# A change to a kernel

A Trainium2 kernel in raw Bass. Each change is traced through the code before it is run; then its result is given, and at the end why.

## The inputs

From the reference program:

~~~python
D_MODEL = 1024
BATCH = 1
SEQ = 128
DEPTH = 1
DEC_BATCH = 1
DEC_SEQ = 512
PAST_LEN = 128
GRID_W = 64
EPS = 1e-6
MLA_HEADS = 8
MLA_NOPE = 64
MLA_ROPE = 32
MLA_V = 64
Q_LORA = 256
KV_LORA = 128
ROPE_BASE = 10000.0
ATTN_BLOCK = 128
RET_HEADS = 4
RET_DK = 128
RET_DV = 128
RET_CHUNK = 64
MIX_A = MLA_HEADS * MLA_V
MIX_B = RET_HEADS * RET_DV
IN_SIZES = (Q_LORA, KV_LORA, MLA_ROPE, RET_HEADS * RET_DK, RET_HEADS * RET_DK, MIX_B, MIX_B, D_MODEL, D_MODEL)
D_IN = Q_LORA + KV_LORA + MLA_ROPE + 2 * RET_HEADS * RET_DK + 2 * MIX_B + 2 * D_MODEL
PEER_HEADS = 8
PEER_DQ = 256
N_KEYS = 128
N_EXPERTS = N_KEYS * N_KEYS
PEER_TOPK = 16
PEER_BLOCK = 128
kernel_name = 'hybrid_mla_retention_peer_diffusion_step'
~~~

The reference program's inputs, by name, type and shape:

~~~text
x_prompt: float32 [1, 128, 1024]
x_sample: float32 [1, 512, 1024]
c: float32 [1, 1024]
cache_ckv: float32 [1, 1, 128, 128]
cache_krope: float32 [1, 1, 128, 32]
state_ret_fwd: float32 [1, 1, 4, 128, 128]
state_ret_bwd: float32 [1, 1, 4, 128, 128]
c_ctx: float32 [1024]
w_mod: float32 [1, 1024, 6144]
b_mod: float32 [1, 6144]
norm_mix: float32 [1, 1024]
norm_ffn: float32 [1, 1024]
norm_final: float32 [1024]
w_in: float32 [1, 1024, 4512]
q_norm: float32 [1, 256]
kv_norm: float32 [1, 128]
w_uq: float32 [1, 256, 768]
w_ukv: float32 [1, 128, 1024]
ret_logit_fwd: float32 [1, 4]
ret_logit_bwd: float32 [1, 4]
ret_gn: float32 [1, 512]
w_up_a: float32 [1, 512, 1024]
w_up_b: float32 [1, 512, 1024]
w_o: float32 [1, 1024, 1024]
peer_wq: float32 [1, 1024, 2048]
peer_keys1: float32 [1, 8, 128, 128]
peer_keys2: float32 [1, 8, 128, 128]
peer_u: float32 [1, 16384, 1024]
peer_v: float32 [1, 16384, 1024]
~~~

## The kernel

This version passes the check below. Parts that the changes do not touch are left out, as marked.

~~~python
from contextlib import ExitStack
import numpy as np
import concourse.bass as bass
from concourse import mybir
F32 = mybir.dt.float32
U32 = mybir.dt.uint32
F16 = mybir.dt.float16
BF16 = mybir.dt.bfloat16
ACT = mybir.ActivationFunctionType
ALU = mybir.AluOpType
AX = mybir.AxisListType
P = 128
# ... lines 13 to 21 left out
HEADS, NOPE, ROPE, VD = 8, 64, 32, 64
# ... lines 23 to 28 left out
NK = 128
# ... lines 30 to 32 left out
M_CQ, M_CKV, M_KR, M_RQ, M_RK, M_RV, M_RG, M_GATE, M_END = 0, 2, 3, 4, 8, 12, 16, 20, 36
# ... lines 34 to 71 left out
def build(nc, a, outs):
# ... lines 73 to 78 left out
    with ExitStack() as top:
# ... lines 80 to 94 left out
        Q_UP, Q_U = M_END // 4, M_END // 4 + KC
# ... lines 96 to 111 left out
        class Linear:
# ... lines 113 to 145 left out
            def pairs(q, g):
                if not isinstance(q, int) or q >= Q_U:
                    return {}
                sl, first = (4 * q + 2 * g, {2: PRE_IN}) if q < Q_UP else (4 * (q - Q_UP) + 2 * g, {0: PRE_AT[0], 1: PRE_AT[1]})
                return {k: sl + 2 - n for k, n in first.items() if sl >= n}
            @staticmethod
            def scales(q):
                return {Q_UP: (1, 2), Q_UP + 1: (1, 2), Q_UP + 2: (3,), Q_UP + 3: (3,)}.get(q, (0,)) if isinstance(q, int) else (0,)
# ... lines 154 to 165 left out
            def square(self, act, q, b):
                n = self.turn(q, b)
                act.wait_ge(self.sem("loaded", b), 16 * n + 16)
                act.wait_ge(self.sem("total", b // 2), n)
                act.wait_ge(self.sem("square", (b + 3) % 4), n + 1 if b else n)
                nc.scalar.activation(self.junk[:], self.raw[b][:], ACT.Square, accum_out=self.ssq[:, self.col(b)]
                                     ).then_inc(self.sem("square", b), 1)
            def total(self, pe, q, g):
                n, early = self.turn(q, 2 * g), self.pairs(q, g)
                w = 2 + 2 * len(early)
                pe.wait_ge(self.sem("square", 2 * g), n + 1)
                pe.wait_ge(self.sem("square", 2 * g + 1), n + 1)
# ... lines 178 to 260 left out
            def act_slab(self, act, q, b, left=2):
                if (to := self.ahead(q, b, 3, left)):
                    self.head(act, *to)
                if (to := self.ahead(q, b, 5, left)):
                    self.square(act, *to)
# ... lines 266 to 282 left out
        class Second:
# ... lines 284 to 322 left out
            def load_v(self, sp, i, gp, c_):
                sp.dma_start(self.v_raw[gp][:, c_, :], a["v"][:, ((2 * i + gp) * VG + c_) * D:((2 * i + gp) * VG + c_ + 1) * D]
                             ).then_inc(s(f"vp_ld_vc{gp}"), 16)
# ... lines 326 to 406 left out
        lin = Linear(hidden, "lin", a["w_all"])
        C_MIX, C_FFN, C_QN, C_KVN, C_GN, C_LOG = 0, 8, 16, 18, 19, 23
        with ExitStack() as mixer:
# ... lines 410 to 500 left out
            with ExitStack() as keep:
# ... lines 502 to 512 left out
                with ExitStack() as c1:
# ... lines 514 to 608 left out
                    def _(act):
# ... lines 610 to 617 left out
                        for b in (0, 1):
                            lin.square(act, 0, b)
                        for b in (0, 1):
                            lin.head(act, 0, b)
                        for b in (2, 3):
                            lin.square(act, 0, b)
                        lin.head(act, 0, 2)
                        norm_act(act, "n1", 0, 0, None)
                        lin.square(act, 1, 0)
# ... lines 627 to 660 left out
                        def pre_square(sl):
                            if (p := pre_slab(sl)) is not None:
                                act.wait_ge(s(f"pre_raw_ld2{p % PRAW}"), 16 * (p // PRAW) + 16)
                                act.wait_ge(lin.sem("square", sl % 4), sl // 4 + 1)
# ... lines 665 to 923 left out
                with ExitStack() as c2:
                    W = NLAT + 384
                    CTX, UNITS = 2, 2 + HEADS
# ... lines 927 to 950 left out
                    halfmax = flat_p[:, W:W + 8 * UNITS].rearrange("p (u k) -> p u k", k=8)
                    rowmax = flat_p[:, W + 8 * UNITS:W + 12 * UNITS].rearrange("p (u k) -> p u k", k=4)
# ... lines 953 to 967 left out
                    def slots(body):
                        for u in range(CTX, UNITS):
# ... lines 970 to 978 left out
                    def _(sp):
# ... lines 980 to 986 left out
                        for b in range(4):
                            sp.wait_ge(s("ret_masked"), NT * b + NT)
                            lin.load(sp, Q_UP, b)
                        sp.wait_ge(s("st_state"), 32)
                    @block.scalar
                    def _(act):
# ... lines 993 to 1000 left out
                        def exponent(u, k=0):
                            i = key_at(u, k)
                            act.wait_ge(s("s_mm"), i + 1)
                            if i >= 4:
                                act.wait_ge(s("a_mm"), i - 3)
                            nc.scalar.activation(p_t[i % 4][:], pa[i % 2][:], ACT.Exp, scale=ATT_SCALE
                                                 ).then_inc(s("exp"), 1)
                        def take(u):
                            p, g = u // 2, u % 2
                            act.wait_ge(s("a_mm"), done(u))
                            if p >= 2:
                                act.wait_ge(s("att_lo"), p - 1)
                            mine, other = slice(VD * g, VD * g + VD), slice(VD * (1 - g), VD * (1 - g) + VD)
                            nc.scalar.activation(den[p % 2][mine, :], po[other, :], ACT.Copy).then_inc(s("po_read"), 1)
                            nc.scalar.activation(ov[p % 2][mine, :], po[mine, :], ACT.Copy).then_inc(s("po_read"), 1)
                        def high(p):
                            act.wait_ge(s("att_t"), p + 1)
                            nc.scalar.activation(out_of(h_hi, p), pair_of(ov[p % 2], p), ACT.Copy).then_inc(s("att_hi"), 1)
                        def decays(h):
                            for g in (0, 1):
                                if h:
                                    act.wait_ge(s("dmat"), h)
                                nc.scalar.activation(dec[g], rel[g], ACT.Exp, scale=lg[:, RH * g + h:RH * g + h + 1]
                                                     ).then_inc(s("dec"), 1)
                        def query_decays(h):
                            for g in (0, 1):
                                if h:
                                    act.wait_ge(s("ret_st"), h)
                                nc.scalar.activation(qdec[g][:], steps[g][:, :], ACT.Exp,
                                                     scale=lg[:, RH * g + h:RH * g + h + 1]).then_inc(s("qexp"), 1)
                        for h in range(RH):
                            nc.scalar.activation(proj[:, M_RG + h, :], proj[:, M_RG + h, :], ACT.Silu).then_inc(s("silu_g"), 1)
                        act.wait_ge(s("lg_abs"), 1)
                        nc.scalar.activation(lgw[:, 1, :], lgw[:, 0, :], ACT.Exp, scale=-1.0).then_inc(s("lg_exp"), 1)
                        negate(0)
                        negate(1)
                        exponent(0)
                        exponent(1)
                        negate(2)
                        act.wait_ge(s("kst_mul"), 1)
                        nc.scalar.activation(ksteps[:], ksteps[:], ACT.Exp).then_inc(s("kst_exp"), 1)
                        act.wait_ge(s("lg_done"), 1)
                        act.wait_ge(s("ret_ld"), 16 * 9)
                        decays(0)
                        take(0)
                        def body(u, k, i):
                            if k == 0:
                                take(u - 1)
                                exponent(u, 0)
                                exponent(u, 1)
                            if k < 3:
                                exponent(u, k + 2)
                            if k == 2 and u + 1 < UNITS:
                                negate(u + 1)
                            if u == CTX and k < 3:
                                decays(k + 1)
                            if i % NT == NT - 2 and i < PIECES - 2:
                                query_decays((i + 2) // NT)
                            h = u - CTX - 3
                            if k == 4 and 0 <= h < RH:
                                act.wait_ge(s("centred"), h + 1)
                                nc.scalar.activation(t, y_t[:, h, :], ACT.Square).then_inc(s("gn_sq"), 1)
                            h = u - CTX - 4
                            if k == 1 and 0 <= h < RH:
                                act.wait_ge(s("gn_vared"), h + 1)
                                nc.scalar.activation(root, var, ACT.Abs_reciprocal_sqrt).then_inc(s("gn_root"), 1)
                            if u == UNITS - 1 and k == 2:
                                act.wait_ge(s("ret_av"), PIECES)
                                act.wait_ge(s("ret_st"), RH)
                                lin.head(act, Q_UP, 0)
                            if u == UNITS - 1 and k == 3:
                                take(u)
                            if k == 3 and 0 <= h < RH:
                                act.wait_ge(s("ret_scaled"), 1)
                                act.wait_ge(s("ret_out"), h + 1)
                                nc.scalar.activation(h_hi[:, RH + h, :], y_t[:, h, :], ACT.Copy, scale=hscale[:, 2:3]
                                                     ).then_inc(s("ret_hi"), 1)
                            if u == CTX + 1 and k < RH:
                                act.wait_ge(s("silu_g"), k + 1)
                                nc.scalar.activation(h_lo[:, RH + k, :].bitcast(BF16), proj[:, M_RG + k, :], ACT.Square,
# ... lines 1081 to 1088 stand in the diff
                    def _(dve):
                        link = Chain(dve, s("dve2"))
                        V = nc.vector
                        x = cols[:, C_LOG:C_LOG + 8]
                        def maximum(u, part=0):
                            i = max_at(u, part)
                            dve.wait_ge(s("m_mm"), i + 1)
                            if u < CTX:
                                V.tensor_reduce(rowmax[:, u, :], pm[i % 2][:, :].rearrange("p (i n) -> p i n", i=4),
                                                AX.X, ALU.max).then_inc(s("m_read"), 1)
                            else:
                                V.tensor_reduce(halfmax[:, u, part:part + 1], pm[i % 2][:, 0:NH2], AX.X, ALU.max
                                                ).then_inc(s("m_read"), 1)
                        def both_halves(u):
                            dve.wait_ge(s("m_read"), max_at(u, 7) + 1)
                            V.tensor_reduce(rowmax[:, u, :], halfmax[:, u, :].rearrange("p (q h) -> p q h", h=2),
                                            AX.X, ALU.max).then_inc(s("maxed"), 1)
                        def invert(p, half):
                            dve.wait_ge(s("po_read"), 4 * p + 4)
                            cs = slice(256 * half, 256 * half + 256)
                            V.reciprocal(den[p % 2][:, cs], den[p % 2][:, cs]).then_inc(s("inverted"), 1)
                        def normalise(p):
                            dve.wait_ge(s("inverted"), 2 * p + 2)
                            V.scalar_tensor_tensor(out=ov[p % 2][:], in0=ov[p % 2][:], scalar=hscale[:, 1:2], in1=den[p % 2][:],
                                                   op0=ALU.mult, op1=ALU.mult).then_inc(s("att_t"), 1)
                        def low(p):
                            dve.wait_ge(s("att_hi"), p + 1)
                            V.tensor_tensor(out_of(h_lo, p), pair_of(ov[p % 2], p), out_of(h_hi, p), ALU.subtract
                                            ).then_inc(s("att_lo"), 1)
                        def turned(k):
                            dve.wait_ge(s("turned3"), k + 1)
                            dst = rv_tok[:, k, :] if k < NT else rk_tok
                            V.tensor_copy(dst, (rs, ry)[k % 2][:, :]).then_inc(s("turned3_read"), 1)
                        def decay_matrix(h):
                            dve.wait_ge(s("dec"), 2 * h + 2)
                            link(V.tensor_tensor(dec[0], dec[0], msk[0], ALU.mult))
                            link(V.tensor_tensor(dec[1], dec[1], msk[1], ALU.mult))
                            V.tensor_tensor(dmat[h][:], dec[0], dec[1], ALU.add).then_inc(s("dmat"), 1)
                        def query_decays(h):
                            dve.wait_ge(s("qexp"), 2 * h + 2)
                            for g in (0, 1):
                                V.tensor_tensor(qdec[g][:], qdec[g][:], proj[:, M_RQ + h, NCTX:N], ALU.mult
                                                ).then_inc(s("qdec"), 1)
                        def ret_low(h):
                            dve.wait_ge(s("ret_hi"), h + 1)
                            V.scalar_tensor_tensor(out=h_lo[:, RH + h, :], in0=y_t[:, h, :], scalar=hscale[:, 2:3],
                                                   in1=h_hi[:, RH + h, :], op0=ALU.mult, op1=ALU.subtract
                                                   ).then_inc(s("ret_lo"), 1)
                        def mask(i):
                            h, j = i // NT, i % NT
                            if j == 0:
                                dve.wait_ge(s("dmat"), h + 1)
                            dve.wait_ge(s("ret_sc"), i + 1)
                            if i >= 2:
                                dve.wait_ge(s("ret_av"), i - 1)
                            n, c0 = (NCTX, 384) if j == 0 else (NLAT, 384 - P * (j - 1))
                            V.scalar_tensor_tensor(out=scm[i % 2][:, 0:n], in0=rs[:, 0:n], scalar=RET_SCALE,
                                                   in1=dmat[h][:, c0:c0 + n], op0=ALU.mult, op1=ALU.mult
                                                   ).then_inc(s("ret_masked"), 1)
                        link(V.tensor_scalar(lgw[:, 0, :], x, -1.0, None, ALU.mult))
                        V.tensor_tensor(lgw[:, 0, :], lgw[:, 0, :], x, ALU.max).then_inc(s("lg_abs"), 1)
                        maximum(0)
                        maximum(1)
                        for k in range(5):
                            turned(k)
                        for part in range(4):
                            maximum(2, part)
                        turned(5)
                        for part in range(4, 8):
                            maximum(2, part)
                        both_halves(2)
                        dve.wait_ge(s("att_total"), 1)
                        act_scale(dve, link, 1, pr[:, 400:400 + NALL // P], "att_scaled")
                        maximum(3, 0)
                        maximum(3, 1)
                        dve.wait_ge(s("lg_exp"), 1)
                        link(V.tensor_scalar(lgw[:, 2, :], lgw[:, 1, :], 2.0, None, ALU.add))
                        link(V.reciprocal(lgw[:, 3, :], lgw[:, 2, :]))
                        link(V.tensor_tensor(lgw[:, 4, :], lgw[:, 1, :], lgw[:, 3, :], ALU.mult))
                        link(V.tensor_tensor(lgw[:, 5, :], lgw[:, 4, :], lgw[:, 4, :], ALU.mult))
# ... lines 1169 to 1195 left out
                        def body(u, k, i):
# ... lines 1197 to 1203 left out
                            if u + 2 < UNITS and k < 4:
# ... lines 1205 to 1262 left out
                            if u == UNITS - 1 and k in (0, 3):
                                lin.scale(dve, Q_UP, k // 3)
                        slots(body)
                        last = UNITS // 2 - 1
# ... lines 1267 to 1270 left out
                        dve.wait_ge(s("a_mm"), key_at(UNITS))
                        lin.rest(dve, Q_UP, 0)
                        low(last)
                    @block.tensor
                    def _(pe):
# ... lines 1276 to 1402 left out
                        def body(u, k, i):
# ... lines 1404 to 1412 left out
                            if k == 1 and 0 <= h < RH:
                                pe.wait_ge(s("gn_sq"), h + 1)
                                pe.wait_ge(s("m_read"), max_at(u + 2, 2) if u + 2 < UNITS else max_at(UNITS))
                                mean_of(t, "gn_var")
                                pe.wait_ge(s("gn_vared"), h + 1)
                            if u + 2 < UNITS and k < 4:
                                maximum(u + 2, 2 * k)
                                maximum(u + 2, 2 * k + 1)
                            if k == 2 and u + 1 < UNITS:
# ... lines 1422 to 1429 left out
                            if k == 4 and 0 <= h < RH:
                                pe.wait_ge(s("y_lat"), h + 1)
                                pe.wait_ge(s("y_ctx"), h + 1)
                                pe.wait_ge(s("m_read"), max_at(min(u + 2, UNITS - 1), 7) + 1)
# ... lines 1434 to 1437 left out
                            if u == UNITS - 1 and k in (0, 2):
                                if k == 0:
                                    pe.wait_ge(s("qrow"), UNITS)
                                lin.total(pe, Q_UP, k // 2)
# ... lines 1442 to 1446 left out
            with ExitStack() as c4:
# ... lines 1448 to 1469 left out
                def slabs_in(slab):
                    for sl in range(LAST):
                        slab(sl, Q_UP + sl // 4, sl % 4, 1 if sl >= LAST - 4 else 2)
                @block.sync
                def _(sp):
# ... lines 1475 to 1485 left out
                    for m in range(KC):
                        for g in (0, 1):
                            sp.dma_start(gates[g][m], gates_d[m + KC * g]).then_inc(s(f"gate_ld{m}"), 16)
                        lin.load(sp, Q_UP + 1 + m // 4, m % 4)
# ... lines 1490 to 1494 left out
                    for sl in range(4 + KC, LAST + 4):
                        lin.load(sp, Q_UP + sl // 4, sl % 4)
# ... lines 1497 to 1518 left out
                def _(act):
# ... lines 1520 to 1526 left out
                    def pre_head(sl):
                        for n in (0, 1):
                            if (p := pre_slab(sl, n)) is not None:
                                act.wait_ge(lin.sem("scaled", sl % 4 // 2), Q_UP + 1 + sl // 4)
# ... lines 1531 to 1537 left out
                    for b in (1, 2):
                        lin.head(act, Q_UP, b)
                    lin.square(act, Q_UP + 1, 0)
# ... lines 1541 to 1552 left out
                    def slab(sl, q, b, left):
                        if UP < sl <= WO:
                            m = sl - 1
                            act.wait_ge(lin.sem("evac", m % 4), Q_UP + 1 + m // 4)
# ... lines 1557 to 1559 left out
                        if WO < sl <= WQ:
                            m = sl - 1
                            act.wait_ge(lin.sem("evac", m % 4), Q_UP + 1 + m // 4)
# ... lines 1563 to 1574 left out
                def _(dve):
                    link = Chain(dve, s("dve4"))
                    lin.inverse(dve, Q_UP, 0)
                    for b in (1, 2):
                        lin.rest(dve, Q_UP, b)
# ... lines 1580 to 1588 left out
                    def slab(sl, q, b, left):
# ... lines 1590 to 1612 left out
                        if sl < WO:
                            for g, what in enumerate(("first", "product")):
                                dve.wait_ge(lin.sem(what, b), q + 1 - (Q_UP if g == 0 else 0))
# ... lines 1616 to 1705 left out
        second = Second(hidden)
# ... lines 1707 to 1715 left out
        with ExitStack() as c5:
# ... lines 1717 to 1728 left out
            assert all((x < FULL or y < SHORT) for x in range(TOPK) for y in range(TOPK) if (x + 1) * (y + 1) <= TOPK)
            cand = sb(c5, "cand", [P, NCAND])
            cand2 = sb(c5, "cand2", [P, NCAND])
            cval = sb(c5, "cval", [P, PH, TOPK])
            cidx = sb(c5, "cidx", [P, PH, TOPK], U32)
            part = sb(c5, "part", [P, 2, PICKS], U32)
            partf = sb(c5, "partf", [P, 3, PICKS])
            part_t = sb(c5, "part_t", [P, 2, PICKS], F16)
            eq, iota_a = (second.places[:, n * TOPK * PICKS:(n + 1) * TOPK * PICKS].rearrange("p (a j) -> p a j", a=TOPK)
                          for n in (0, 1))
            pick = sb(c5, "pick", [P, 3, PICKS])
            red = sb(c5, "red", [P, 2, PH])
            hold = sb(c5, "hold", [P, 8])
            pick_t = sb(c5, "pick_t", [P, 4, P], F16)
            iota_r = sb(c5, "iota_r", [P, NK])
            iota_x = sb(c5, "iota_x", [P, NK, QB], F16)
            slots = [second.onehots[:, n, :].rearrange("p (g k n) -> p g k n", g=2, k=NK) for n in range(9)]
            o1, o2 = slots[0:3], [slots[3 + 2 * b:5 + 2 * b] for b in range(3)]
            stage = [second.region[:, b * NK * WB:(b + 1) * NK * WB].rearrange("p (k n) -> p k n", k=NK) for b in (0, 1)]
            ga = [activated[:, b * NLAT:(b + 1) * NLAT] for b in range(4)]
            o1_t = [sb(c5, f"oh_turned{b}", [P, 2, QB, NK], F16) for b in range(3)]
            h_tok = sb(c5, "h_tok", [P, D])
            ident_h = sb(c5, "ident_h", [P, P], F16)
            dots = sb(c5, "dots", [P, PICKS])
            dot_junk = sb(c5, "dot_junk", [P, D], BF16)
            banks = [pb(c5, f"u_ps{b}", [P, 1, 512]) for b in (0, 1)]
            ps_p = pb(c5, "ps_p", [P, 3, P])
            ps_w = [pb(c5, f"ps_w{b}", [P, QB, NK]) for b in (0, 1)]
            ps_tot = pb(c5, "u_tot", [P, 4])
            ps_h = pb(c5, "ps_h", [P, 2, 512])
            lin.parts = [slice(NCTX, N)]
            second.total_ps = ps_h[:, 0, 0:4].rearrange("p (g n) -> p g n", g=2)
            lin.ps, lin.total_ps = banks, [ps_tot[:, 0:2], ps_tot[:, 2:4]]
            ROUTE_OPS = 16 * 5 + PH * 7
            iota_f = eq[:, :, :].rearrange("p a j -> p (a j)").bitcast(F32)[:, 0:NK * QB]
            def at(t, m):
                return Q_U + LEAD // 4 + (SEG // 4) * t + m // 4, m % 4
            block = c5.enter_context(nc.Block())
            @block.gpsimd
            def _(pool):
                pool.wait_ge(s("rows0"), 1)
                pool.wait_ge(s("lin_sc_st0"), 48)
                for j in range(PICKS):
                    if j >= NG:
                        pool.wait_ge(s("dot"), j - NG + 1)
                    nc.gpsimd.indirect_dma_start(
                        out=row[j % NG][:], out_offset=None, in_=a["u_rows"],
                        in_offset=bass.IndirectOffsetOnAxis(ap=rows0[:, j:j + 1], axis=0)).then_inc(s(f"ld_urow{j % NG}"), 16)
                for j in range(NG):
                    pool.wait_ge(s("dot"), PICKS - NG + j + 1)
                    second_row(j)
            @block.sync
            def _(sp):
                sp.dma_start(iota_r[:], a["iota_r"]).then_inc(s("ld_iota"), 16)
                sp.dma_start(iota_f, a["iota_x"]).then_inc(s("ld_iota"), 16)
                sp.dma_start(sc[:, :, :].rearrange("p m k -> p (m k)"), scores_d[0]).then_inc(s("ld_sc"), 16)
                def quad(q):
                    for b in range(4):
                        lin.load(sp, q, b)
                lin.load(sp, Q_U + 1, 3)
                run(sp, Q_U + 2, Q_U + LEAD // 8, quad)
                def scores(r):
                    sp.wait_ge(s("routed"), ROUTE_OPS * r)
                    sp.dma_start(sc[:, :, :].rearrange("p m k -> p (m k)"),
                                 scores_d[bass.ds(r, 1)].rearrange("o p m -> p (o m)")).then_inc(s("ld_sc"), 16)
                quad(Q_U + LEAD // 8)
                scores(1)
                run(sp, Q_U + LEAD // 8 + 1, Q_U + LEAD // 4, quad)
                def tile(t, more):
                    for m in range(SEG):
                        q, b = at(t, m)
                        if not lin.pre(q, b):
                            lin.load(sp, q, b)
                        if lin.pre(q - 1, b):
                            lin.load_pre(sp, q - 1, b)
                        if m == PLAIN + 3 and more:
                            if t == NTD - 2:
                                sp.wait_ge(s("lin_sc_st0"), 48)
                            scores(t + 2)
                for t in range(NTD):
# ... lines 1809 to 1818 stand in the diff
                                sp.wait_ge(s(f"gates_mm{half}"), NBATCH * NTD)
                        second.load_v(sp, 0, 1, m - (NK - 6))
                    if m == NK - 2:
                        sp.wait_ge(s("wgt_st1"), 16 * PIECES * NTD)
                        for b in range(4):
                            sp.wait_ge(s(f"vp_act_st{b}"), 16)
                        second.load_a(sp, 0, 0)
                sp.wait_ge(s("routed"), ROUTE_OPS * NT)
                sp.wait_ge(s("picked"), 2 * NT)
                for b in range(4):
                    sp.wait_ge(s(f"vp_act_st{b}"), 32)
                second.load_a(sp, 0, 1)
            @block.scalar
            def _(act):
                def turn_onehot(t, k):
                    act.wait_ge(s("oh1"), NBATCH * t + k + 1)
                    nc.scalar.activation(o1_t[k % 3][:], o1[k % 3].rearrange("p g k n -> p g n k"), ACT.Copy
                                         ).then_inc(s("oh1_turned"), 1)
                def column(q, b, left=2, batch=None):
                    lin.act_slab(act, q, b, left)
                    if (to := lin.ahead(q, b, 3, left)):
                        lin.inverse_act(act, *to)
                    if batch:
                        turn_onehot(*batch)
                    lin.wait_out(act, q, b)
                    act.wait_ge(s(f"vp_act_st{b}"), 16 * (q - Q_U))
                    n = 4 * (q - QA) + b
                    nc.scalar.activation(ga[b][:], lin.ps[b % 2][:, 0, :], ACT.Gelu_apprx_tanh,
                                         scale=lin.pre_inv[:, n:n + 1] if lin.pre(q, b) else lin.out_inv[:, 0, b:b + 1]
                                         ).then_inc(lin.sem("evac", b), 1)
                    act.wait_ge(lin.sem("evac", b), q + 1)
                    act.dma_start(act_d[bass.ds(4 * (q - Q_U) + b, 1)].rearrange("o p m -> p (o m)"), ga[b][:]
                                  ).then_inc(s(f"vp_act_st{b}"), 16)
                def quad(q):
                    for b in range(4):
                        column(q, b)
                nc.scalar.activation(lin.pre_inv[:], lin.pre_inv[:], ACT.Copy, scale=hinv[:, 0:1]).then_inc(s("pre_inverse"), 1)
                lin.square(act, Q_U + 1, 0)
                for b in range(3):
                    lin.inverse_act(act, Q_U, b)
                act.wait_ge(s("pre_inverse"), 1)
                run(act, Q_U, Q_U + LEAD // 8, quad)
                act.wait_ge(s("softmax_in"), 1)
                nc.scalar.activation(pick[:, 2, :], pick[:, 2, :], ACT.Exp).then_inc(s("softmax_exp"), 1)
                for half in (0, 1):
                    act.wait_ge(s("h_turned"), 1)
                    nc.scalar.activation(h_tok[:, half * 512:half * 512 + 512], ps_h[:, half, :], ACT.Copy).then_inc(s("h_tok"), 1)
                run(act, Q_U + LEAD // 8, QA - 2, quad)
                quad(QA - 2)
                quad(QA - 1)
                def evict(t, k):
                    blk = k // (NBATCH // 2)
                    if k % (NBATCH // 2) == 0:
                        act.wait_ge(s(f"wgt_st{blk}"), 16 * PIECES * t)
                    for half in (0, 1):
                        n0 = (k % (NBATCH // 2)) * OB + half * QB
                        act.wait_ge(s(f"gates_mm{half}"), NBATCH * t + k + 1)
                        nc.scalar.activation(stage[blk][:, :, n0:n0 + QB],
                                             ps_w[half][:, :, :].rearrange("p n k -> p k n"), ACT.Copy,
                                             scale=1.0 / GATE_UP).then_inc(s(f"gates_read{half}"), 1)
                def store_piece(t, blk, n, pieces):
                    if n == 0:
                        for half in (0, 1):
                            act.wait_ge(s(f"gates_read{half}"), NBATCH * t + (blk + 1) * (NBATCH // 2))
                    w = NK // pieces
                    act.dma_start(wgt_d[:, 2 * t + blk, n * w * WB:(n + 1) * w * WB],
                                  stage[blk][:, n * w:(n + 1) * w, :].rearrange("p k n -> p (k n)")
                                  ).then_inc(s(f"wgt_st{blk}"), 16)
                def tile(t):
                    for m in range(SEG):
                        if m == PLAIN - 1:
                            act.wait_ge(s("softmax_in"), t + 2)
                            nc.scalar.activation(pick[:, 2, :], pick[:, 2, :], ACT.Exp).then_inc(s("softmax_exp"), 1)
                        column(*at(t, m), batch=(t, m - PLAIN) if m >= PLAIN else None)
                        if t and m == 0:
                            evict(t - 1, NBATCH - 1)
                        if m > PLAIN:
                            evict(t, m - PLAIN - 1)
                        if t and m < PIECES:
                            store_piece(t - 1, 1, m, PIECES)
# ... lines 1899 to 2498 left out
~~~

## The check

Each version is built for the chip and then run in the instruction-level simulator with its race detector on. The run must end, and the outputs must be finite and agree with the reference within bounds. A version can fail by a data race, a semaphore race, a deadlock, NaN or inf, wrong values, a read of memory that it has not written, or a refusal by the build. The simulator fills memory that was never written with NaN and refuses most reads of bytes that still belong to an earlier tile.

## Change 1, to the kernel above

~~~diff
--- before.py
+++ after.py
@@ -1081,8 +1081,10 @@
                                                      accum_out=hsum[:, 2, k:k + 1]).then_inc(s("ret_gsq"), 1)
                             if k == 1 and u % 2:
                                 high(u // 2 - 1)
-                            if u == UNITS - 2 and k < 4:
-                                lin.square(act, Q_UP, k)
+                            if u == UNITS - 3 and k:
+                                lin.square(act, Q_UP, k - 1)
+                            if u == UNITS - 2 and k == 0:
+                                lin.square(act, Q_UP, 3)
                         slots(body)
                         high(UNITS // 2 - 1)
                     @block.vector
@@ -1809,10 +1811,10 @@
                     tile(t, t < NTD - 1)
                 for m in range(NK - TAIL, NK):
                     lin.load(sp, Q_U + m // 4, m % 4)
-                    if NK - 11 <= m < NK - 7:
-                        if m == NK - 11:
+                    if NK - 8 <= m < NK - 4:
+                        if m == NK - 8:
                             sp.wait_ge(s("wgt_st0"), 16 * PIECES * NTD)
-                        second.load_v(sp, 0, 0, m - (NK - 11))
+                        second.load_v(sp, 0, 0, m - (NK - 8))
                     if NK - 6 <= m < NK - 2:
                         if m == NK - 6:
                             for half in (0, 1):
~~~

### Trace

1. The diff has two hunks.
   - Hunk 1 (ACT, block c2): the `Q_UP` squares move from `u == UNITS - 2, k < 4` to `u == UNITS - 3 and k` (slab `k - 1`), plus `u == UNITS - 2 and k == 0` (slab 3). It touches `lin.raw[b]`, `lin.junk`, `lin.ssq[:, col(b)]`, and semaphores `loaded`, `total`, `square`.
   - Hunk 2 (SP, block c5): `load_v(0, 0, c)` and its `wgt_st0` wait move from m = NK-11..NK-8 to m = NK-8..NK-5. It touches `second.v_raw[0]` and `vp_ld_vc0`.

2. Hunk 2 first, since it is short. With NK = 128, the old trips are m = 117..120 and the new ones 120..123. The index `m - (NK - 8)` runs 0, 1, 2, 3, so the same four chunks are loaded once each. The wait `wgt_st0 >= 16 * PIECES * NTD` still stands before chunk 0. At m = 122 and 123 the queue also issues chunks 0 and 1 of `load_v(0, 1, ...)`, which use another buffer and `vp_ld_vc1`. Does a later issue lose an ordering? The SP queue passes the same wait before writing `v_raw[0]`, only later in its stream. The lower bound from TAIL is less demanding than before. Nothing fails here on the printed lines.

3. Hunk 1: which values does k take? UNITS = 2 + 8 = 10 and CTX = 2, so u runs 2..9. The body of `slots` is left out, but its users fix k. ACT has `if k == 4 and 0 <= h < RH` with h = u - 5, which increments `gn_sq`; at u = 7 this is h = 2. PE at u = 8, k = 1 has h = 2 and waits `gn_sq >= 3`. That third increment can come only from ACT at u = 7, k = 4. So k = 4 is reached at u = 7, which is UNITS - 3.

4. Run the new conditions.
   - u = 7, k = 0: `k` is false, nothing.
   - u = 7, k = 1, 2, 3: squares of slabs 0, 1, 2.
   - u = 7, k = 4: `k` is true, so `lin.square(act, Q_UP, 3)`.
   - u = 8, k = 0: `lin.square(act, Q_UP, 3)` again.
   Slab 3 is squared twice for one quad. The old lines gave k = 0..3, once per slab.

5. Are the squares early enough to block? SP loads slab b after `ret_masked >= NT * b + NT`; slab 3 needs 20. The guard `i < PIECES - 2` and the head h = 0 norm at u = 5 point to the pieces finishing before u = 7. The exact slot index is in left-out lines, so a cycle is not shown.

6. Does the second square wait for the first? Its waits are `loaded[3] >= 16n + 16`, `total[1] >= n` and `square[2] >= n + 1`, all already met by the first call. Nothing waits for `square[3]`. Both calls write `junk[:]` and `ssq[:, col(3)]`. Between them, at u = 8, k = 0, are `take(7)`, `exponent(8, 0)` and `exponent(8, 1)`. `take(7)` waits for `a_mm` of unit 7, whose last exponential was issued at u = 7, k = 2. `exponent(8, 1)` waits for `a_mm >= i - 3`, also fed by older exponentials. No wait there returns from an instruction issued after the first square. The design chains squares through `square[(b + 3) % 4]` because of the shared `junk`, and the duplicate bypasses that link. The Trainium skill's VectorE page warns that a same-engine read-after-write needs a semaphore, with a ScalarE accumulator case measured; for this write-after-write the skill does not say.

7. Does the extra increment matter afterwards? Take n as the turn of (Q_UP, 3). `square[3]` ends at n + 2 instead of n + 1. `total(Q_UP + 1, 1)` waits `square[3] >= n + 2` (turn advances by one), already true before the real square of (Q_UP + 1, 3) runs. Its other `square` wait, `square[2] >= n + 2`, covers slab 2 only. So where no other wait covers slab 3, PE can read `ssq` column 3 while ACT is yet to write it. Likewise `square(Q_UP + 2, 0)` waits on `square[3]` and is released one turn early. No printed line takes the surplus away.

8. Weighing: the duplicate is certain on every schedule. The first consequences are two unordered writes to `junk` and `ssq`, then PE's read of `ssq` against ACT's write in c4. Stale sums could also give wrong values, but the race detector should speak earlier. A semaphore-race label is a second candidate. The forecast is failure by a data race around slab 3's square.

Verdict before the run: it fails with a data race (chance of passing: 8 in 100).

### Result

The version failed with a data race.

~~~text
RaceCondition: Single-core race (core 0)
READ(lin_ssq) without proper synchronization with prior op WRITE(lin_ssq) which is Activation instruction #525, but this READ is only synchronized with Activation instructions through #523.
Prior Instruction I-6363 : ACT Activation wait:S[lin_square2]>=18 out=[dt.bfloat16@lin_junk_set:[[1024, 128], [1, 1024]], dt.float32@lin_ssq_set+7:[[12, 128], [1, 1]]] in=[dt.float32@lin_raw_set+3072:[[4096, 128], [1, 1024]], 0, 1, 0] func=ActivationFunctionType.Square  update:S[lin_square3]++1
Current Instruction I-8933 :  PE Matmult wait:S[lin_scaled0]>=18 out=[dt.float32@mrg_spare_set+6:[[2048, 128], [1, 2]]] in=[dt.float32@lin_ssq_set+6:[[12, 128], [1, 2]], dt.float32@ones_set:[[128, 128], [1, 128]]] start_tensor_calc=True stop_tensor_calc=True tile_size=(128, 128) tile_position=(0, 0)  update:S[lin_total1]++1
~~~

## Trying a fix

Steps 3 and 4 hold, and so does step 7's surplus in `square[3]`. The write to `lin_ssq_set+7`, waiting `lin_square2` >= 18, is slab 3's square of quad 17; the surplus `lin_square3` lets PE's total pass first, synchronized only through #523. Bounding `k` removes the duplicate and keeps the new placement.

~~~diff
--- before.py
+++ after.py
@@ -1082,5 +1082,5 @@
                             if k == 1 and u % 2:
                                 high(u // 2 - 1)
-                            if u == UNITS - 3 and k:
+                            if u == UNITS - 3 and 1 <= k < 4:
                                 lin.square(act, Q_UP, k - 1)
                             if u == UNITS - 2 and k == 0:
~~~

Slabs 0, 1 and 2 are squared at u = 7 and slab 3 once at u = 8, so `square[3]` again equals the number of quads squared and each total waits for its own write. The earlier placement could still block on loads gated by `ret_masked` >= 20, but the pieces likely end before u = 7. The later `load_v` keeps its wait and count. A pass is expected. Chance of passing: 92 in 100.

The patched version passed the check.

The pass confirms that one square per slab restores the count, so the patch cures the fault; it was not run on a chip. It adds no order and gives up nothing but the repeated call. "Quad 17" was stated as fact, but it rests on the left-out `turn`, as the end of the pieces before u = 7 rests on left-out lines. No other printed place shows the slip. The `load_v` hunk was not tested alone.

## Why change 1 failed

The rule comes from the code: each `square` count must stand for one quad's square of that slab, since `total` waits for `n + 1` and trusts it. Before the change, `u == UNITS - 2 and k < 4` gave one call per slab.

A chip could be harmed: the Trainium skill's architecture page calls unsynchronised access between engines a real hazard, and PE could take a stale sum.

The trace in hindsight. The forecast was right. Step 4 decided it, and step 7 carried the surplus to PE's early read.

Step 6 is false in "Between them, at u = 8, k = 0, are `take(7)`, `exponent(8, 0)` and `exponent(8, 1)`": `if k < 3: exponent(u, k + 2)` adds `exponent(8, 2)`. Step 8 is false in "The first consequences are two unordered writes to `junk` and `ssq`": the report names an ssq write against PE's read, at a count of 18, likely later than the `Q_UP + 1` of step 7. Step 6's "No wait there returns from an instruction issued after the first square" likely fails with it. `exponent(8, 2)` waits for scores in the `pa` buffer that `exponent(8, 0)` read, so PE must have waited for that exponential, which ACT issued after the first square. That would order the two squares, but PE's lines are left out. Why PE's reads for the quads before the reported one raised nothing is not visible.

Step 3 used PE's left-out definition of h, and step 5 guessed at piece timing. The pass shows that the moved squares and the `load_v` shift, taken together, are clean in the simulator.

To carry over. When a per-slab call moves to another loop trip, list every k that the loop reaches, including the last, and count the calls per slab. A repeated call leaves a cumulative semaphore ahead, and the race may surface many quads later.
